# Gated-delta and attention mixing, retention, convolution and feed-forward layers

A Trainium2 kernel in Tile, and a series of changes to it. Each change is traced through the code, then its result is given.

The kernel holds 256 tokens of width 1024 in `x` and runs one layer after another on it, with every large product done as three matmuls on high and low float32r parts. `load_w` brings weights in on nc.sync, rounds them to H on nc.scalar and takes L as the remainder on nc.vector. The gated-delta part inverts 64-row unit triangles: 16-row blocks by a substitution on `tb`, passed through the DRAM tiles td and ud, then two merge levels with `units`. Meanwhile the generator `fill` supplies projections and attention steps, which calls to `go` draw between the steps of the main line. Tile orders the engines by tracked accesses and hands out slots per tag, and `after` adds ordering edges on one engine where a key is present in `last`.

## The inputs

The reference program's inputs, by name, type and shape:

~~~text
x: float32 [1, 256, 1024]
w_in: float32 [1, 1024, 3600]
w_out: float32 [1, 1024, 1024]
conv_w: float32 [1, 4, 1536]
A_log: float32 [1, 8]
dt_bias: float32 [1, 8]
gdn_norm_w: float32 [1, 64]
rel_bias: float32 [8, 32]
pre_mix_norm: float32 [1, 1024]
post_mix_norm: float32 [1, 1024]
pre_mlp_norm: float32 [1, 1024]
post_mlp_norm: float32 [1, 1024]
w_up: float32 [1, 1024, 4096]
w_down: float32 [1, 4096, 1024]
g_mix_2: float32 [1, 1024]
w_in_2: float32 [1, 1024, 11264]
w_conv_2: float32 [1, 3, 1024]
dec_f_2: float32 [1, 4]
dec_b_2: float32 [1, 4]
g_ret_2: float32 [1, 2048]
w_a_out_2: float32 [1, 1024, 1024]
w_r_out_2: float32 [1, 2048, 1024]
w_o_2: float32 [1, 1024, 1024]
g_ffn_2: float32 [1, 1024]
w_ff_gate_2: float32 [1, 1024, 2816]
w_ff_up_2: float32 [1, 1024, 2816]
w_ff_down_2: float32 [1, 2816, 1024]
g_final_2: float32 [1024]
~~~

## The kernel

This version passes the check below. Parts that the changes do not touch are left out, as marked.

~~~python
import math
from contextlib import ExitStack, contextmanager
import numpy as np
import concourse.bass as bass
import concourse.tile as tile
from concourse import mybir
from concourse._compat import with_exitstack
from concourse.masks import make_identity
F32 = mybir.dt.float32
F32R = mybir.dt.float32r
AF = mybir.ActivationFunctionType
ALU = mybir.AluOpType
AX = mybir.AxisListType
PSUM = bass.MemoryType.PSUM
S = 256
D = 1024
NH = 8
EPS = 1e-6
NEG = -1e30
FF1 = 4096
FF2 = 2816
FUSED = (1,)
OFF = (4, 3)
WT0 = 6
TAIL_DOWN = ((0, 5), (1, 5))
TAIL_FF = 5
TAIL_A = ((0, 4), (1, 4))
TAIL_R = ((0, 3), (1, 3))
TAIL_O = ((0, 5), (1, 5))
YR_OFF = 1
WBUFS = 6
RBUFS = 3
GATE_H = ("sq", "xh", "xh", None, "ln")
GATE_L = ("xs", "xl", "xl", None, "g")
TAIL = 4
FILL = (1.3, 2.6, 3.9, 7.8, 1.3, 2.6, 1.3, 3.9, 3.9, 2.6, 2.6, 7.8, 2.6, 7.8)
BANKS = {"mm": 3, "sd": 3, "at": 2}
SLOTS = {"t": 20, "g": 26, "j": 2, "n": 4, "h": 5, "k": 8}
def shape_constants():
# ... lines 40 to 58 left out
    items["eye16"] = np.tile((np.arange(16)[:, None] == np.arange(16)[None, :]).reshape(1, 256), (128, 1))
# ... lines 60 to 84 left out
CONST, COFF = shape_constants()
NMIX = COFF["cos"][0] // 512
@with_exitstack
def body(ctx: ExitStack, tc: tile.TileContext, I: dict, cst: bass.AP, out: bass.AP, dbg=None):
    nc = tc.nc
    P = 128
    def dump(name, ap):
        if dbg is not None:
            dbg(name, ap)
    const = ctx.enter_context(tc.tile_pool(name="const", bufs=1))
    wpool = ctx.enter_context(tc.tile_pool(name="wpool", bufs=1))
    xpool = ctx.enter_context(tc.tile_pool(name="xpool", bufs=1))
    small = ctx.enter_context(tc.tile_pool(name="small", bufs=3))
    psum = ctx.enter_context(tc.tile_pool(name="psum", bufs=1, space=PSUM))
    dram = ctx.enter_context(tc.tile_pool(name="dram", bufs=1, space=bass.MemoryType.DRAM))
    uid = [0]
    def nm(s):
        uid[0] += 1
        return f"{s}_{uid[0]}"
    def T2(name, dt=F32, shape=None, tag="t"):
        return xpool.tile(shape or [P, 512], dt, tag=tag, name=nm(name), bufs=SLOTS[tag])
    def G2(name, dt=F32, shape=None):
        return T2(name, dt, shape, "g")
    def T1(name, tag="h"):
        return xpool.tile([P, 256], F32, tag=tag, name=nm(name), bufs=SLOTS[tag])
    def sm(name, n):
        return small.tile([P, n], F32, tag=f"{name}{n}", name=nm(name))
    def bank(tag):
        return psum.tile([P, 512], F32, tag=tag, name=nm(tag), bufs=BANKS[tag])
    def mmps():
        return bank("mm")
    def sdps():
        return bank("sd")
    def atps():
        return bank("at")
    def act(o, i, f, **kw):
        nc.scalar.activation(o, i, f, **kw)
    def tt(o, a, b, op, eng=None):
        (eng or nc.vector).tensor_tensor(o, a, b, op=op)
    def stt(o, a, s, b, op0, op1):
        nc.vector.scalar_tensor_tensor(o, a, s, b, op0=op0, op1=op1)
    MUL, ADD, SUB, MAX = ALU.mult, ALU.add, ALU.subtract, ALU.max
    ones = const.tile([P, P], F32, name="ones")
    nc.vector.memset(ones, 1.0)
    act(ones[:, 0:1], ones[:, 0:1], AF.Square)
    x = xpool.tile([P, 2, D], F32, tag="x", name="x")
    xin = I["x"][0].rearrange("(t p) d -> p t d", p=P)
    def load_x(t):
        for gs in (slice(0, 512), slice(512, D)):
            nc.sync.dma_start(x[:, t, gs], xin[:, t, gs])
    load_x(0)
    last, started = {}, []
    @contextmanager
    def after(what):
        if what in last:
            with tc.issue_after(last[what].ins):
                yield
        else:
            yield
    def row_bcast(name, eng=None):
        a = I[name]
        h = [xpool.tile([P, 512], F32, tag="wb", name=nm("wb"), bufs=4) for _ in range(2)]
        with after("pow"):
            for i in range(2):
                (eng or nc.gpsimd).dma_start(h[i], bass.AP(tensor=a.tensor, offset=a.offset + i * 512,
                                                           ap=[[0, P], [1, 512]]))
        return h
    load_x(1)
    wb_pre = row_bcast("pre_mix_norm", nc.sync)
    ident = const.tile([P, P], F32, name="ident")
    make_identity(nc, ident)
    neghalf = const.tile([P, 32], F32, name="neghalf")
    nc.gpsimd.memset(neghalf, -0.5)
    zero = const.tile([P, 256], F32, name="zero")
    nc.gpsimd.memset(zero, 0.0)
    CT = {}
    def load_consts(first, n):
        for i in range(first, first + n):
            CT[i] = T2("cs") if i else C0
            with after("pow"):
                nc.gpsimd.dma_start(CT[i], cst[:, i * 512:(i + 1) * 512])
    def C(name):
        o, w = COFF[name]
        return CT[o // 512][:, o % 512:o % 512 + w]
    def load_w(w, k0, nk, c0, ncol):
        raw = wpool.tile([P, nk, ncol], F32, tag="raw", name=nm("raw"), bufs=RBUFS)
        nc.sync.dma_start(raw, w[k0 * P:(k0 + nk) * P, c0:c0 + ncol].rearrange("(k p) n -> p k n", p=P))
        H = wpool.tile([P, nk, ncol], F32R, tag="wh", name=nm("wh"), bufs=WBUFS)
        L = wpool.tile([P, nk, ncol], F32R, tag="wl", name=nm("wl"), bufs=WBUFS)
        n = len(started)
        started.append(1)
        with after(GATE_H[n] if n < len(GATE_H) else None):
            act(H, raw, AF.Copy)
        with after(GATE_L[n] if n < len(GATE_L) else None):
            tt(L, raw, H.bitcast(F32), SUB)
        return H, L
    def mm(o, a, b, start=True, stop=True):
        nc.tensor.matmul(o, a, b, start=start, stop=stop)
    def mm3(o, lh, ll, rh, rl, start, stop):
        mm(o, lh, rh, start, False)
        mm(o, lh, rl, False, False)
        mm(o, ll, rh, False, stop)
    class Chan:
        def __init__(self, n, name, tags="tt"):
            self.h, self.l = [], []
            self.grow(n, name, tags)
        def grow(self, n, name, tags):
            self.h += [T2(name + "h", F32R, [P, 2, S], tags[0]) for _ in range(n // 2)]
            self.l += [T2(name + "l", F32R, [P, 2, S], tags[1]) for _ in range(n // 2)]
        def at(self, k, t=None):
            s = slice(0, S) if t is None else slice(t * P, (t + 1) * P)
            return self.h[k // 2][:, k % 2, s], self.l[k // 2][:, k % 2, s]
    def gemm_tok_steps(w, c0, X, evac):
        ps = [mmps() for _ in range(2)]
        for q in range(4):
            H, L = load_w(w, 2 * q, 2, c0, 512)
            for t in range(2):
                for k in range(2):
                    kk = 2 * q + k
                    mm3(ps[t], *X.at(kk, t), H[:, k, :], L[:, k, :], kk == 0, kk == 7)
            if q == 3:
                for t in range(2):
                    evac(t, ps[t])
            yield 2.6
    later = []
    def put_off(f, n):
        later.append([n, f])
    def piece():
        for it in list(later):
            it[0] -= 1
            if it[0] <= 0:
                later.remove(it)
                it[1]()
    def gemm_ch_steps(w, c0, X, evac):
        ps = mmps()
        for f in range(2):
            H, L = load_w(w, 0, 8, c0 + f * P, P)
            o = ps[:, f * 256:(f + 1) * 256]
            for k in range(8):
                XH, XL = X.at(k)
                mm(o, H[:, k, :], XH, k == 0, False)
                mm(o, H[:, k, :], XL, False, False)
                last["step"] = nc.tensor.matmul(o, L[:, k, :], XH, start=False, stop=k == 7)
            if f == 1:
                evac(ps)
            piece()
            yield 2.6
    def gemm_tok(*a):
        for _ in gemm_tok_steps(*a):
            pass
    def gemm_ch(*a):
        for _ in gemm_ch_steps(*a):
            pass
    GS = [slice(0, 512), slice(512, D)]
    class GemmK:
        def __init__(self, w, nk, quarters=False):
            self.w, self.nk, self.k, self.ps, self.held = w, nk, 0, None, {}
            self.cols = GS + [slice(512, 768), slice(768, D)]
            self.parts = ((0, 1), (0, 2, 3) if quarters else (0, 1))
        def load(self, kk):
            if self.ps is None:
                self.ps = [[mmps(), mmps()], [mmps(), atps()]]
                if len(self.parts[1]) == 3:
                    self.ps[1].extend((self.ps[1][1], sdps()))
            if kk not in self.held:
                self.held[kk] = load_w(self.w, kk, 1, 0, D)
            return self.held[kk]
        def use(self, X, kk, t, g):
            H, L = self.load(kk)
            gs = self.cols[g]
            mm3(self.ps[t][g][:, :gs.stop - gs.start], *X.at(kk, t), H[:, 0, gs], L[:, 0, gs],
                kk == 0, kk == self.nk - 1)
        def rows(self, X, t, ks, by_half=False):
            for kk in ks:
                self.load(kk)
            for kk, g in ([(kk, g) for g in self.parts[t] for kk in ks] if by_half
                          else [(kk, g) for kk in ks for g in self.parts[t]]):
                self.use(X, kk, t, g)
        def step(self, X):
            for t in range(2):
                self.rows(X, t, (self.k,))
            self.k += 1
        def finish(self, X, tail=((0, TAIL), (1, TAIL))):
            while self.k < self.nk - sum(c for t, c in tail if t == 0):
                self.step(X)
            at = [self.k, self.k]
            for n, (t, c) in enumerate(tail):
                ks = range(at[t], at[t] + c)
                at[t] += c
                self.rows(X, t, ks, at[t] == self.nk)
            return self.ps
    def gemm_k(w, nk, X, *a):
        return GemmK(w, nk).finish(X, *a)
    def gemm_head(groups, X):
        ps = [[None] * 2 for _ in groups]
        def use(gr, q, t, H, L):
            if q == 0:
                ps[gr][t] = atps() if (gr, t) == (0, 1) else mmps()
            for k in range(2):
                kk = 2 * q + k
                mm3(ps[gr][t], *X.at(kk, t), H[:, k, :], L[:, k, :], kk == 0, kk == 7)
            if q == 3:
                groups[gr][2](t, ps[gr][t])
            piece()
        chunks = [(gr, q) for gr in range(2) for q in range(4)]
        for part in (chunks[:6], chunks[6:]):
            W = [load_w(groups[gr][0], 2 * q, 2, groups[gr][1], 512) for gr, q in part]
# ... lines 292 to 294 left out
    def rstd(o, ss, n, dim):
        ms = sm("ms", n)
        nc.vector.tensor_scalar(ms, ss, 1.0 / dim, EPS, op0=MUL, op1=ADD)
        tt(o, ms, neghalf[:, :n], ALU.pow, nc.gpsimd)
# ... lines 299 to 311 left out
    def rms_of(srcs, gate="xs"):
        ss = sm("ss", 2)
        for i in range(2):
            last["sq"] = nc.scalar.activation(T2("junk", tag="j"), srcs[i], AF.Square, scale=1.0 / 32, accum_out=ss[:, i:i + 1])
        ms, r = sm("ms", 1), sm("r", 1)
        with after(gate):
            stt(ms, ss[:, 0:1], EPS, ss[:, 1:2], ADD, ADD)
        last["pow"] = nc.gpsimd.tensor_tensor(r, ms, neghalf[:, :1], op=ALU.pow)
        return r
    def rms_row(xt, wb, fused=False, gate="xs"):
        xs = [T2("xs", tag="n") for _ in range(2)]
        if not fused:
            for i in range(2):
                tt(xs[i], xt[:, GS[i]], wb[i], MUL)
        r = rms_of([xt[:, gs] for gs in GS], gate)
        for i in range(2):
            if fused:
                last["xs"] = nc.vector.scalar_tensor_tensor(xs[i], xt[:, GS[i]], r, wb[i], op0=MUL, op1=MUL)
            else:
                last["xs"] = nc.vector.tensor_scalar(xs[i], xs[i], r, None, op0=MUL)
        return xs
    def rms_T(xt, wb, X, t):
        row_T(rms_row(xt, wb, t in FUSED), X, t)
    def row_T(row, X, t):
        for i, xs in enumerate(row):
            ps = atps() if i else sdps()
            for k in range(4):
                nc.tensor.transpose(ps[:, k * P:(k + 1) * P], xs[:, k * P:(k + 1) * P], ident)
            split_T(ps, X, 4 * i, t)
    def post_norm_add(ps, wb, xt):
        r = rms_of(ps)
        tmp = [T2("pw", tag="n") for _ in range(2)]
        for i in range(2):
            tt(tmp[i], ps[i], wb[i], MUL)
        for i in range(2):
            stt(xt[:, GS[i]], tmp[i], r, xt[:, GS[i]], MUL, ADD)
    xr = [rms_row(x[:, t, :], wb_pre, True, None) for t in range(2)]
    C0 = T2("cs")
    X = Chan(8, "xT")
    for t in range(2):
        row_T(xr[t], X, t)
        last[f"xh{t}"], last[f"xl{t}"] = last["xh"], last["xl"]
    rows = const.tile([P, P], F32, name="rows")
    nc.gpsimd.memset(rows, 0.0)
    gnw_ = I["gdn_norm_w"]
    with after("pow"):
        nc.gpsimd.dma_start(rows[0:48, :], I["conv_w"][0].rearrange("j (f p) -> (j f) p", p=P))
        nc.gpsimd.dma_start(rows[48:72, :], I["w_conv_2"][0].rearrange("j (f p) -> (j f) p", p=P))
        nc.gpsimd.dma_start(rows[72:88, :], I["g_ret_2"][0].rearrange("(f p) -> f p", p=P))
        nc.gpsimd.dma_start(rows[88:89, :], bass.AP(tensor=gnw_.tensor, offset=gnw_.offset, ap=[[0, 2], [1, 64]]))
    chan = const.tile([P, P], F32, name="chan")
    tap1 = lambda j, f: chan[:, j * 12 + f:j * 12 + f + 1]
# ... lines 364 to 366 left out
    def head_scalars(names):
        h = const.tile([P, 8 * 2 if names[0] == "A_log" else 8], F32, name=nm("hs"))
        w = h.shape[1] // 2
        with after("pow"):
            for i, n in enumerate(names):
                a = I[n]
                nc.gpsimd.dma_start(h[:, i * w:(i + 1) * w], bass.AP(tensor=a.tensor, offset=a.offset, ap=[[0, P], [1, w]]))
        return h
    hs = head_scalars(("A_log", "dt_bias"))
    load_consts(0, NMIX)
    def log1p_exp_neg_abs(src, n):
        a, u, w, l, d, rw = (sm("lp" + c, n) for c in "auwldr")
        act(a, src, AF.Abs)
        act(u, a, AF.Exp, scale=-1.0)
        nc.vector.tensor_scalar(w, u, 1.0, None, op0=ADD)
        last["ln"] = nc.scalar.activation(l, w, AF.Ln)
        stt(d, w, -1.0, u, ADD, SUB)
        nc.vector.reciprocal(rw, w)
        tt(d, d, rw, MUL)
        tt(l, l, d, SUB)
        return l
    w_in = I["w_in"][0]
    def h8(ap):
        return ap.rearrange("p (h d) -> p h d", h=8)
    def a4(ap):
        return ap.rearrange("p (a n) -> p a n", a=4)
    def hb(ap):
        return ap[:, :, None].to_broadcast([P, 8, 64])
    def cb(name):
        return C(name)[:, None, :].to_broadcast([P, 8, 64])
    def pe(ap, e):
        return ap.rearrange("p (a e d) -> p a e d", a=4, e=2)[:, :, e, :]
    Y, Z, V = [None] * 6, [None] * 2, [None] * 2
    QT, KT = [None] * 2, [None] * 2
    BIAS, LG, PT = {}, {}, {}
    mix = Chan(0, "mix")
    def qkv(i):
        def conv_evac(ps):
# ... lines 405 to 408 left out
            for j in range(2):
                act(a[j], xp[j], AF.Copy, scale=tap1(3, 2 * i + j))
            for tap, sh in ((2, 1), (1, 2), (0, 3)):
                for j in range(2):
# ... lines 413 to 417 left out
    def att_in(i):
        def qk_evac(ps):
            s_ = T2("aqk")
            act(s_, ps, AF.Copy)
            (QT if i < 2 else KT)[i % 2] = s_.rearrange("p (a n) -> p a n", a=2)
        yield from gemm_ch_steps(w_in, 256 * i, X, qk_evac)
    def z_in():
        def z_evac(t, ps):
            Z[t] = T2("z")
            act(Z[t], ps, AF.Silu)
        yield from gemm_tok_steps(w_in, 3072, X, z_evac)
    def v_in():
        def v_evac(t, ps):
            V[t] = T2("av")
            act(V[t], ps, AF.Copy)
        yield from gemm_tok_steps(w_in, 1024, X, v_evac)
    vd = dram.tile([8, 512], F32, name="vd")
    def bias_in():
        relT = const.tile([32, 8], F32, name="relT")
        with after("pow"):
            nc.gpsimd.dma_start(relT, I["rel_bias"].rearrange("h b -> b h"))
        vps = sdps()
        mm(vps[:8, :256], relT, C("hot")[:32, :])
        vec = T2("vec", tag="j")
        nc.gpsimd.memset(vec, NEG)
        nc.vector.tensor_copy(vec[:8, 127:383], vps[:8, :256])
        nc.sync.dma_start(vd, vec[:8, :])
    def bias_tile(a, e):
        v = vd[:, :]
        b = T2("bias")
        nc.sync.dma_start(b, bass.AP(tensor=v.tensor, offset=v.offset + (4 * a + e) * 512,
                                       ap=[[1, P], [1024, 2], [1, 256]]))
        BIAS[a, e] = b.rearrange("p (a k) -> p a k", a=2)[:, :, ::-1]
    def logits(a, e):
        er = slice(e * 64, (e + 1) * 64)
        pl0, pl1 = atps(), atps()
        for j in range(2):
            q_, k_ = QT[a][er, j, :], KT[a][er, j, :]
            mm(pl0[:, j * P:(j + 1) * P], q_[:, 0:P], k_[:, 0:P])
            mm(pl1[:, j * S:(j + 1) * S], q_[:, P:S], k_)
        bs = BIAS[a, e]
        lg0, lg1 = T1("lg0", "k"), T2("lg1")
        l0 = lg0.rearrange("p (j k) -> p j k", j=2)
        l1 = lg1.rearrange("p (j k) -> p j k", j=2)
        stt(l0, pl0[:, 0:S].rearrange("p (j k) -> p j k", j=2), 0.125, bs[:, :, P:S], MUL, ADD)
        stt(l1, pl1.rearrange("p (j k) -> p j k", j=2), 0.125, bs, MUL, ADD)
        nm_, sm_, rs_ = sm("nmx", 4), sm("sme", 4), sm("rse", 4)
        nc.vector.tensor_reduce(nm_[:, 0:2], l0, axis=AX.X, op=MAX, negate=True)
        nc.vector.tensor_reduce(nm_[:, 2:4], l1, axis=AX.X, op=MAX, negate=True)
        for j in range(2):
            act(l0[:, j, :], l0[:, j, :], AF.Exp, bias=nm_[:, j:j + 1], accum_out=sm_[:, j:j + 1])
            act(l1[:, j, :], l1[:, j, :], AF.Exp, bias=nm_[:, 2 + j:3 + j], accum_out=sm_[:, 2 + j:3 + j])
        nc.vector.reciprocal(rs_, sm_)
        for j in range(2):
            nc.vector.tensor_scalar(l0[:, j, :], l0[:, j, :], rs_[:, j:j + 1], None, op0=MUL)
            nc.vector.tensor_scalar(l1[:, j, :], l1[:, j, :], rs_[:, 2 + j:3 + j], None, op0=MUL)
        LG[a, e] = l0, l1
        yield 1.3
    def probs_T(a, e):
        l0, l1 = LG[a, e]
        pt0, pt1 = T2("pt0"), T1("pt1", "k")
        pp, pp1 = atps(), atps()
        for j in range(2):
            nc.tensor.transpose(pp[:, j * S:j * S + P], l0[:, j, :], ident)
            nc.tensor.transpose(pp[:, j * S + P:(j + 1) * S], l1[:, j, 0:P], ident)
            nc.tensor.transpose(pp1[:, j * P:(j + 1) * P], l1[:, j, P:S], ident)
        act(pt0, pp, AF.Copy)
        act(pt1, pp1[:, 0:S], AF.Copy)
        PT[a, e] = pt0.rearrange("p (j n) -> p j n", j=2), pt1.rearrange("p (j n) -> p j n", j=2)
        yield 0.7
    def att_out(a):
        mix.grow(2, "mix", "tt")
        po = atps()
        for j in range(2):
            for e in range(2):
                er = slice(e * 64, (e + 1) * 64)
                h = 2 * (2 * a + j) + e
                hc = slice(h * 64, (h + 1) * 64)
                mm(po[er, j * S:(j + 1) * S], V[0][:, hc], PT[a, e][0][:, j, :], True, False)
                mm(po[er, j * S + P:(j + 1) * S], V[1][:, hc], PT[a, e][1][:, j, :], False, True)
        act(mix.h[a], po.rearrange("p (j n) -> p j n", j=2), AF.Copy)
        tt(mix.l[a], po.rearrange("p (j n) -> p j n", j=2), mix.h[a].bitcast(F32), SUB)
        dump(f"oatt{a}", mix.h[a].bitcast(F32).rearrange("p j n -> p (j n)"))
        yield 2.0
    def fill():
        yield from qkv(2)
        yield from qkv(3)
        yield "k"
        yield from qkv(0)
        bias_in()
        yield from qkv(1)
        yield "q"
        yield from qkv(4)
        yield from qkv(5)
        yield "v"
        bias_tile(0, 0)
        yield from att_in(0)
        yield from att_in(2)
        yield from logits(0, 0)
        bias_tile(0, 1)
        yield from att_in(1)
        yield from logits(0, 1)
        bias_tile(1, 0)
        yield from z_in()
        yield "z"
        yield from probs_T(0, 0)
        yield from att_in(3)
        yield from logits(1, 0)
        bias_tile(1, 1)
        yield from probs_T(0, 1)
        yield from v_in()
        yield from logits(1, 1)
        yield from att_out(0)
        yield from probs_T(1, 0)
        yield from w_out_steps(2)
        yield from probs_T(1, 1)
        yield from att_out(1)
    side, passed = fill(), set()
    def go(what):
        while what not in passed if isinstance(what, str) else what > 0:
            c = next(side, None)
            if c is None:
                return
            if isinstance(c, str):
                passed.add(c)
            elif not isinstance(what, str):
                what -= c
    wout = GemmK(I["w_out"][0], 8)
    def w_out_steps(upto):
        while wout.k < upto:
            wout.step(mix)
            yield 2.6
    H, L = load_w(w_in, 0, 8, 3584, 16)
    pab = sdps()
    for k in range(8):
        XH, XL = X.at(k)
        mm(pab[:16, :S], H[:, k, :], XH, k == 0, False)
        mm(pab[:16, :S], H[:, k, :], XL, False, False)
        last["pab"] = nc.tensor.matmul(pab[:16, :S], L[:, k, :], XH, start=False, stop=k == 7)
    go(FILL[0])
    abT = T1("abT")
    last["ab"] = nc.vector.tensor_copy(abT[:16, :S], pab[:16, :S])
    with after("pab"):
        pc = sdps()
        nc.tensor.transpose(pc[:, :P], rows, ident)
    nc.vector.tensor_copy(chan, pc[:, :P])
    pab2 = sdps()
    for t in range(2):
        nc.tensor.transpose(pab2[:, t * 16:(t + 1) * 16], abT[:16, t * P:(t + 1) * P], ident[:16, :16])
    ab = sm("ab", 32)
    nc.vector.tensor_copy(ab, pab2[:, :32])
    ab = ab.rearrange("p (t c) -> p t c", t=2)
    nA = sm("nA", 8)
    with after("xh"):
        act(nA, hs[:, 0:8], AF.Exp)
    xa = sm("xa", 16)
    tt(xa.rearrange("p (t h) -> p t h", t=2), ab[:, :, 0:8], hs[:, None, 8:16].to_broadcast([P, 2, 8]), ADD)
    beta = sm("beta", 16)
    act(beta.rearrange("p (t h) -> p t h", t=2), ab[:, :, 8:16], AF.Exp, scale=-1.0)
    nc.vector.tensor_scalar(beta, beta, 1.0, None, op0=ADD)
    nc.vector.reciprocal(beta, beta)
    sp = log1p_exp_neg_abs(xa, 16)
    stt(sp, xa, 0.0, sp, MAX, ADD)
    g = sm("g", 16)
    last["g"] = nc.vector.scalar_tensor_tensor(
        g.rearrange("p (t h) -> p t h", t=2), sp.rearrange("p (t h) -> p t h", t=2), -1.0,
        nA[:, None, :].to_broadcast([P, 2, 8]), op0=MUL, op1=MUL)
    dump("g", g)
    dump("beta", beta)
    go("k")
    def tile_h(ap, t):
        return ap[:, t * 8:(t + 1) * 8]
    R1 = [G2("R1") for _ in range(2)]
    for t in range(2):
        tt(h8(R1[t]), hb(tile_h(g, t)), cb("tri"), MUL)
    gm = sm("gm", 32)
    tt(gm.rearrange("p (t c h) -> p t c h", t=2, c=2),
       g.rearrange("p (t h) -> p t h", t=2)[:, :, None, :].to_broadcast([P, 2, 2, 8]),
       C("chunk")[:, None, :, None].to_broadcast([P, 2, 2, 8]), MUL)
    EU, EB, EA = [], [], []
    for t in range(2):
        px = sdps()
        mm(px, C("ones_bd"), R1[t], True, False)
        mm(h8(px), C("ntri"), hb(tile_h(g, t)), False, True)
        ea = G2("ea")
        act(ea, px, AF.Abs)
        EA.append(ea)
    pg = sdps()
    mm(pg[:, 0:16], C("ntri"), g)
    mm(pg[:, 16:32], C("aft"), g)
    mm(pg[:, 32:64], ones, gm)
    go(FILL[1])
    def tok_major(i0, t):
        ps = sdps()
        for f in range(4):
            nc.tensor.transpose(ps[:, f * P:(f + 1) * P], Y[i0 + f // 2][:, f % 2, t * P:(t + 1) * P], ident)
        return ps
    def inv_norm(p_, name):
        sq = G2("sq")
        act(sq, p_, AF.Square)
        ss = sm("ss" + name, 8)
        nc.vector.tensor_reduce(ss, h8(sq), axis=AX.X, op=ADD)
        r = sm("rn" + name, 8)
        rstd(r, ss, 8, 1.0)
        return r
    def turned(src):
        ps = sdps()
        for a in range(4):
            nc.tensor.transpose(ps[:, a * P:(a + 1) * P], src[:, a * P:(a + 1) * P], ident)
        return ps
    def pair_products(kt, rt, out, scale):
        ga = sdps(), sdps()
        for c in range(2):
            cr = slice(c * 64, (c + 1) * 64)
            for a in range(4):
                for e in range(2):
                    er = slice(e * 64, (e + 1) * 64)
                    mm(ga[e][cr, a * 64:(a + 1) * 64], a4(kt)[er, a, cr], a4(rt)[er, a, cr])
        for e in range(2):
            tt(pe(out, e), a4(ga[e][:, 0:256]), pe(scale, e), MUL)
    UN, BS = 64 * 65, 16 * 65
    md, td, ud = (dram.tile([128, BS], F32, name=n) for n in ("md", "td", "ud"))
    def in_units(d, t, c):
        d = d[:, :]
        return bass.AP(tensor=d.tensor, offset=d.offset + (16 * t + c) * UN, ap=[[64, 64], [2 * UN, 8], [1, 64]])
    def in_blocks(d):
        d = d[:, :]
        return bass.AP(tensor=d.tensor, offset=d.offset, ap=[[BS, P], [64, 16], [1, 16]])
    KBE, KD, KT_, MM, BL = [], [], [], [], []
    for d in (td, ud):
        nc.sync.dma_start(d[:, :].rearrange("p (r n) -> p r n", r=5),
                          zero[:, None, :208].to_broadcast([P, 5, 208]))
    pk = [tok_major(2, t) for t in range(2)]
    rk = [inv_norm(pk[t], "k") for t in range(2)]
    go(FILL[2])
    kn = [G2("kn") for t in range(2)]
    for t in range(2):
        tt(h8(kn[t]), h8(pk[t]), hb(rk[t]), MUL)
    for t in range(2):
        kt = G2("kt")
        tn = turned(kn[t])
        act(kt, tn, AF.Copy)
        KT_.append(kt)
    for t in range(2):
        ee = G2("ee")
        act(ee, EA[t], AF.Exp, scale=-1.0)
        eb = G2("eb")
        tt(h8(eb), h8(ee), hb(tile_h(beta, t)), MUL, nc.gpsimd)
        eu = G2("eu")
        tt(h8(eu), h8(ee), cb("tri"), MUL, nc.gpsimd)
        EU.append(eu)
        EB.append(eb)
        dump(f"eu{t}", eu)
    EC, ER, GL, FB = sm("ec", 16), sm("er", 16), sm("gl", 32), sm("fb", 16)
# ... lines 672 to 674 left out
    tt(FB, beta, EC, MUL)
    go(FILL[3])
    for t in range(2):
        m = G2("m")
        pair_products(KT_[t], KT_[t], m, EB[t])
        MM.append(m)
        for c in range(2):
            nc.sync.dma_start(in_units(md, t, c), h8(m)[c * 64:(c + 1) * 64])
        dump(f"kn{t}", kn[t])
        dump(f"m{t}", m)
    def units(ps, lhs, rhs):
        for h in range(8):
            for c in range(2):
                cr, hc = slice(c * 64, (c + 1) * 64), slice(h * 64, (h + 1) * 64)
                mm(ps[cr, hc], lhs(cr, hc), rhs(cr, hc))
    for t in range(2):
        kbe, kd = G2("kbe"), G2("kd")
        tt(h8(kbe), h8(kn[t]), hb(tile_h(FB, t)), MUL, nc.gpsimd)
        tt(h8(kd), h8(kn[t]), hb(tile_h(ER, t)), MUL, nc.gpsimd)
        KBE.append(kbe)
        KD.append(kd)
    go("q")
    go(FILL[4])
    VB, AT, QDT = [], [], []
    pq = [tok_major(0, t) for t in range(2)]
    rq = [inv_norm(pq[t], "q") for t in range(2)]
    tb_, ub_, mb_, tmp_ = (T1(n) for n in ("tb", "ub", "mb", "tmpb"))
    tb, ub, mb, tmp = (z_.rearrange("p (i j) -> p i j", i=16) for z_ in (tb_, ub_, mb_, tmp_))
    nc.gpsimd.tensor_copy(tb_, C("eye16"))
    nc.sync.dma_start(mb, in_blocks(md))
    for j in range(15):
        n, w = 15 - j, j + 1
        tt(tmp[:, :n, :w], mb[:, j + 1:, j:j + 1].to_broadcast([P, n, w]),
           tb[:, j:j + 1, :w].to_broadcast([P, n, w]), MUL, nc.gpsimd)
        tt(tb[:, j + 1:, :w], tb[:, j + 1:, :w], tmp[:, :n, :w], SUB, nc.gpsimd)
    last["sub"] = nc.gpsimd.tensor_copy(ub, tb.rearrange("p i j -> p j i"))
    nc.sync.dma_start(in_blocks(td), tb)
    nc.sync.dma_start(in_blocks(ud), ub)
    for t in range(2):
        bl = []
        for s in (16, 32):
            b = G2("b")
            with after("sub"):
                tt(h8(b), h8(MM[t]), cb(f"lev{s}"), MUL, nc.gpsimd)
            bl.append(b)
        BL.append(bl)
    go(FILL[5])
    qn, qd = [G2("qn") for t in range(2)], [G2("qd") for t in range(2)]
    for t in range(2):
        fq, fqd = sm("fq", 8), sm("fqd", 8)
        nc.vector.tensor_scalar(fq, rq[t], 0.125, None, op0=MUL)
        tt(fqd, fq, tile_h(EC, t), MUL)
        tt(h8(qn[t]), h8(pq[t]), hb(fq), MUL)
        tt(h8(qd[t]), h8(pq[t]), hb(fqd), MUL)
        dump(f"qn{t}", qn[t])
    qt = []
    for t in range(2):
        qt.append(G2("qt"))
        tn = turned(qn[t])
        act(qt[t], tn, AF.Copy)
        QDT.append(G2("qdt"))
        tn = turned(qd[t])
        act(QDT[t], tn, AF.Copy)
    go(FILL[6])
    for t in range(2):
        at = G2("at")
        pair_products(KT_[t], qt[t], at, EU[t])
        AT.append(at)
        dump(f"at{t}", at)
    go("v")
    go(FILL[7])
    for t in range(2):
        vb = G2("vb")
        tv = tok_major(4, t)
        tt(h8(vb), h8(tv), hb(beta[:, t * 8:(t + 1) * 8]), MUL)
        VB.append(vb)
    go(FILL[8])
    U, T = [None] * 2, [None] * 2
    for t in range(2):
        T[t], U[t] = G2("T"), G2("U")
        for d, o in ((ud, U[t]), (td, T[t])):
            for c in range(2):
                nc.sync.dma_start(h8(o)[c * 64:(c + 1) * 64], in_units(d, t, c))
        dump(f"u16{t}", U[t])
    go(FILL[9])
    for si, s in enumerate((16, 32)):
        q, pt = [None] * 2, [None] * 2
        for t in range(2):
            ps = sdps()
            b, u0 = BL[t][si], U[t]
            units(ps, lambda cr, hc: b[cr, hc], lambda cr, hc: u0[cr, hc])
            q[t] = G2("Q")
            act(q[t], ps, AF.Copy)
        go(FILL[10])
        tn = [None] * 2
        for t in range(2):
            qq, t0 = q[t], T[t]
            if s < 32:
                pt = sdps()
                units(pt, lambda cr, hc: qq[cr, hc], lambda cr, hc: t0[cr, hc])
                tn[t] = G2("T")
                tt(tn[t], t0, pt, SUB)
        for t in range(2):
            qq, t0, u0 = q[t], T[t], U[t]
            pu = sdps()
            units(pu, lambda cr, hc: t0[cr, hc], lambda cr, hc: qq[cr, hc])
            U[t] = G2("U")
            tt(U[t], u0, pu, SUB)
        T = tn
        go(FILL[11])
    for t in range(2):
        dump(f"u{t}", U[t])
    USB, WT = [], []
    for t in range(2):
        pu = sdps()
        units(pu, lambda cr, hc: U[t][cr, hc], lambda cr, hc: VB[t][cr, hc])
        us = G2("us")
        act(us, pu, AF.Copy)
        wt = G2("wt")
        for c in range(2):
            cr = slice(c * 64, (c + 1) * 64)
            pw = sdps()
            for h in range(8):
                hc = slice(h * 64, (h + 1) * 64)
                e, a = h % 2, h // 2
                mm(pw[e * 64:(e + 1) * 64, a * 64:(a + 1) * 64], KBE[t][cr, hc], U[t][cr, hc])
            act(wt[:, c * 256:(c + 1) * 256], pw[:, :256], AF.Copy)
        USB.append(us)
        WT.append(wt.rearrange("p (c a n) -> p c a n", c=2, a=4))
        dump(f"us{t}", us)
        dump(f"wt{t}", wt)
    go("z")
    mixg = Chan(4, "mixg", "gg")
    ST = [G2("st") for _ in range(2)]
    for s_ in ST:
        nc.gpsimd.memset(s_, 0.0)
    def gdn_out(t, po):
        sq = G2("sq")
        act(sq, po, AF.Square)
        ss = sm("oss", 8)
        nc.vector.tensor_reduce(ss, h8(sq), axis=AX.X, op=ADD)
        ro = sm("ro", 8)
        rstd(ro, ss, 8, 64)
        og = G2("og")
        tt(h8(og), h8(po), hb(ro), MUL)
        tt(og, og, Z[t], MUL)
        dump(f"og{t}", og)
# ... lines 822 to 825 left out
    for t in range(2):
        po = sdps()
        vn = USB[t]
        for c in range(2):
            n = 2 * t + c
            cr = slice(c * 64, (c + 1) * 64)
            So, Sn = ST[(n + 1) % 2], ST[n % 2]
            if n > 0:
                pw = sdps()
                for a in range(4):
                    ac = slice(a * P, (a + 1) * P)
                    mm(pw[cr, ac], WT[t][:, c, a, :], So[:, ac])
                tt(vn[cr, :], vn[cr, :], pw[cr, :], SUB)
                go(FILL[12])
                next(late, None)
            if n < 3:
                pst = sdps()
                for a in range(4):
                    ac = slice(a * P, (a + 1) * P)
                    mm(pst[:, ac], KD[t][cr, ac], vn[cr, ac])
                for e in range(2):
                    er = slice(e * 64, (e + 1) * 64)
                    dv = lambda ap: ap[er, :].rearrange("p (a e d) -> p a e d", a=4, e=2)[:, :, e, :]
                    if n == 0:
                        nc.vector.tensor_copy(dv(Sn), dv(pst))
                    else:
                        glv = GL[er, t * 16 + c * 8:t * 16 + (c + 1) * 8].rearrange("p (a e) -> p a e", e=2)[:, :, e:e + 1]
                        tt(dv(Sn), dv(So), glv.to_broadcast([64, 4, 64]), MUL, nc.gpsimd)
                        tt(dv(Sn), dv(Sn), dv(pst), ADD)
            for a in range(4):
                ac = slice(a * P, (a + 1) * P)
                if n > 0:
                    mm(po[cr, ac], QDT[t][:, a * P + c * 64:a * P + (c + 1) * 64], So[:, ac], True, False)
# ... lines 859 to 875 left out
    X = Chan(8, "xT")
# ... lines 877 to 882 left out
    def up_tok(c):
        def evac(t, ps):
            r, hf = G2("relu"), G2("hf")
            act(r, ps, AF.Relu)
            stt(hf, ps, 0.0, r, MAX, MUL)
            put_off(lambda: split_T(turned(hf), hid, 4 * c, t), OFF[0] + t)
        return I["w_up"][0], 512 * c, evac
    gemm_head([up_tok(0), up_tok(1)], X)
    for i in range(4, 16):
        def up_evac(ps, i=i):
            r, hf = G2("relu"), G2("hf")
            act(r, ps, AF.Relu)
            stt(hf, ps, 0.0, r, MAX, MUL)
            hv = hf.rearrange("p (j n) -> p j n", j=2)
            act(hid.h[i], hv, AF.Copy)
            tt(hid.l[i], hv, hid.h[i].bitcast(F32), SUB)
# ... lines 899 to 904 left out
    DEC = []
# ... lines 906 to 913 left out
    X = Chan(8, "xT")
# ... lines 915 to 919 left out
    VH = [[None] * 4 for _ in range(2)]
    VL = [[None] * 4 for _ in range(2)]
    def v_in2(h):
        def evac(t, ps):
            VH[t][h], VL[t][h] = G2("vh", F32R), G2("vl", F32R)
            act(VH[t][h], ps, AF.Copy)
            tt(VL[t][h], ps, VH[t][h].bitcast(F32), SUB)
        return w2, 5120 + 512 * h, evac
    gemm_head([v_in2(0), v_in2(1)], X)
    def cos2(n):
        return C(n)[:, None, :].to_broadcast([P, 2, S])
    QR, KR = [], []
# ... lines 932 to 947 left out
    PH, PL = [], []
# ... lines 949 to 962 left out
    RN = [[None] * 4 for _ in range(2)]
# ... lines 964 to 995 left out
        def sw_evac(t, ps, h=h):
            s_ = G2("sw")
            act(s_, ps, AF.Silu)
            tt(RN[t][h], RN[t][h], s_, MUL)
# ... lines 1000 to 1004 left out
    for i in range(4):
        xc = G2("xc")
        gemm_ch(w2, 256 * i, X, lambda ps: act(xc, ps, AF.Copy))
        u = xpool.tile([P, 2, S + 2], F32, tag="cu", name=nm("cu"), bufs=2)
# ... lines 1009 to 1020 left out
        def gb_evac(ps, i=i, acc=acc):
            yf = G2("cy")
            tt(yf, ps, acc, MUL)
            yv = yf.rearrange("p (j n) -> p j n", j=2)
            act(cv.h[i], yv, AF.Copy)
            tt(cv.l[i], yv, cv.h[i].bitcast(F32), SUB)
            dump(f"cy{i}", yf)
        gemm_ch(w2, 1024 + 256 * i, X, gb_evac)
    GT = [[None] * 4 for _ in range(2)]
    for i in range(4):
        def gate_evac(t, ps, i=i):
            GT[t][i] = G2("gt")
            act(GT[t][i], ps, AF.Tanh, scale=0.5)
        gemm_tok(w2, 9216 + 512 * i, X, gate_evac)
    ps = gemm_k(I["w_a_out_2"][0], 8, cv, TAIL_A)
    MA = [[None] * 2 for _ in range(2)]
# ... lines 1037 to 1053 left out
    X = Chan(8, "xT")
# ... lines 1055 to 1061 left out
    SG = [None] * 2
    def gate_tok(t, ps):
        SG[t] = G2("sg")
        act(SG[t], ps, AF.Silu)
    def ff_tok(t, ps):
        hf = G2("hf")
        tt(hf, ps, SG[t], MUL)
        put_off(lambda: split_T(turned(hf), hid, 0, t), OFF[1] + t)
# ... lines 1070 to 1073 left out
        def ff_evac(ps, i=i, sg=sg):
            hf = G2("hf")
            tt(hf, ps, sg, MUL)
            hv = hf.rearrange("p (j n) -> p j n", j=2)
            act(hid.h[i], hv, AF.Copy)
            tt(hid.l[i], hv, hid.h[i].bitcast(F32), SUB)
# ... lines 1080 to 1110 left out
_INS = [
# ... lines 1112 to 1115 left out
_OUTS = [((1, 256, 1024), "float32")]
def kernel(**inputs):
# ... lines 1118 to 1124 left out
    for name in _INS:
        a = _np.ascontiguousarray(inputs[name])
        arrays[f"in_{name}_dram"] = a
        args[name] = nc.dram_tensor(f"in_{name}_dram", a.shape, _mybir.dt.from_np(a.dtype), kind="ExternalInput").ap()
    arrays["in_const_dram"] = CONST
    cst = nc.dram_tensor("in_const_dram", CONST.shape, F32, kind="ExternalInput").ap()
    outs = [
        nc.dram_tensor(f"out_{i}_dram", shape, _mybir.dt.from_np(_np.dtype(dtype)), kind="ExternalOutput").ap()
# ... lines 1133 to 1140 left out
~~~

## The check

Each version is built for the chip and then run in the instruction-level simulator with its race detector on. The run must end, and the outputs must be finite and agree with the reference within bounds. A version can fail by a data race (a PSUM bank conflict among them), a semaphore race, a deadlock, NaN or inf, wrong values, a read of memory that it has not written, or a refusal by the build. The simulator fills memory that was never written with NaN and refuses most reads of bytes that still belong to an earlier tile. Tile gives a tile its slot at its first write; tiles of one tag take their slots in the order in which the code first writes them, while other ready work may be reordered; a deadlock over slots is found when the kernel is built.

## Change 1, to the kernel above

~~~diff
--- before.py
+++ after.py
@@ -448,13 +448,24 @@
         nc.sync.dma_start(b, bass.AP(tensor=v.tensor, offset=v.offset + (4 * a + e) * 512,
                                        ap=[[1, P], [1024, 2], [1, 256]]))
         BIAS[a, e] = b.rearrange("p (a k) -> p a k", a=2)[:, :, ::-1]
+    LP = {}
+    def logits_mm(a):
+        pl0, pl1 = atps(), (atps(), mmps())
+        for lo in (True, False):
+            for j in range(2):
+                for e in range(2):
+                    er = slice(e * 64, (e + 1) * 64)
+                    q_, k_ = QT[a][er, j, :], KT[a][er, j, :]
+                    if lo:
+                        mm(pl0[:, e * S + j * P:e * S + (j + 1) * P], q_[:, 0:P], k_[:, 0:P])
+                    else:
+                        mm(pl1[e][:, j * S:(j + 1) * S], q_[:, P:S], k_)
+        for e in range(2):
+            LP[a, e] = pl0[:, e * S:(e + 1) * S], pl1[e]
     def logits(a, e):
-        er = slice(e * 64, (e + 1) * 64)
-        pl0, pl1 = atps(), atps()
-        for j in range(2):
-            q_, k_ = QT[a][er, j, :], KT[a][er, j, :]
-            mm(pl0[:, j * P:(j + 1) * P], q_[:, 0:P], k_[:, 0:P])
-            mm(pl1[:, j * S:(j + 1) * S], q_[:, P:S], k_)
+        if e == 0:
+            logits_mm(a)
+        pl0, pl1 = LP[a, e]
         bs = BIAS[a, e]
         lg0, lg1 = T1("lg0", "k"), T2("lg1")
         l0 = lg0.rearrange("p (j k) -> p j k", j=2)
@@ -513,20 +524,20 @@
         bias_tile(0, 0)
         yield from att_in(0)
         yield from att_in(2)
+        bias_tile(0, 1)
         yield from logits(0, 0)
-        bias_tile(0, 1)
+        yield from logits(0, 1)
         yield from att_in(1)
-        yield from logits(0, 1)
         bias_tile(1, 0)
         yield from z_in()
         yield "z"
         yield from probs_T(0, 0)
         yield from att_in(3)
+        bias_tile(1, 1)
         yield from logits(1, 0)
-        bias_tile(1, 1)
+        yield from logits(1, 1)
         yield from probs_T(0, 1)
         yield from v_in()
-        yield from logits(1, 1)
         yield from att_out(0)
         yield from probs_T(1, 0)
         yield from w_out_steps(2)
~~~

The change computes the logits matmuls of both e values together in logits_mm, with one pl0 bank shared by the pair and one pl1 bank taken from mmps, and reorders the fill steps to match. Two things are to be checked: whether every "t", "at" and "mm" tile can get its slot in the new order, and whether matmuls reading different partition halves may write pl0's bank back to back.

`logits_mm` takes two "at" banks, `pl0` and `pl1[0]`, and one "mm" bank, `pl1[1]`, where `BANKS` allows 2 and 3. `att_in(2)` empties its bank in `qk_evac`, and `wout` takes banks only from `w_out_steps(2)` on. Each `logits` call still takes one "t" tile, `lg1`, and the four `lg0` and four `pt1` tiles fit the eight "k" slots. The reordering does not decide the outcome.

`pl0` is [128, 512] in F32, so 2 KiB per partition: one bank. With `lo` true and j = 0, e = 0 reads `QT[a]` and `KT[a]` at partitions 0 to 63 and writes columns 0 to 127. The next matmul, e = 1, reads partitions 64 to 127 and writes columns 256 to 383 on the same 128 output partitions. Both follow each other on nc.tensor with no wait between them.

The start partitions 0 and 64 make these two row tiles, which the array runs concurrently. The Trainium skill's PSUM page says that such writes into one bank and quadrant collide, with an error from four columns up. Each writes 128 columns, so this is a race on the chip too.

Verdict: it fails with a data race.

Result: the version failed with a data race.

~~~text
PsumBankConflict: PSUM bank conflict (core 0): PE WRITE(at_213_1132) and the earlier PE WRITE(at_213_1132) both use PSUM bank 3, partitions 0-31, and nothing orders them: the earlier instruction is PE instruction #492 and engine PE is only synchronized with PE instructions through #491. PSUM collision: two Tensor Engine matmuls from different row tiles (stationary operands at SBUF partitions 0 and 64, tiling mode 64x128) write the same PSUM bank quadrant (partitions 0-127 and 0-127) without ordering. The PE array runs different row tiles of one tiling mode concurrently; on trn2 this is NRT error 1004 (PSUM_COLLISION) at 4 or more fp32 columns per matmul and silently wrong sums at 1-2 columns. Order the two with a semaphore wait, or put them on different banks. (neuron-cc's scheduler fences such pairs, in a pass concourse does not run; Tile serializes the accesses to each PSUM bank.)
[cut]
~~~

## Change 2, to the kernel above

This one passes the check and is taken as given; a later change starts from it.

~~~diff
--- before.py
+++ after.py
@@ -175,8 +175,8 @@
         started.append(1)
         with after(GATE_H[n] if n < len(GATE_H) else None):
             act(H, raw, AF.Copy)
-        with after(GATE_L[n] if n < len(GATE_L) else None):
-            tt(L, raw, H.bitcast(F32), SUB)
+        with after(GATE_L[n] if n < len(GATE_L) else "sub"):
+            last["wl"] = nc.vector.tensor_tensor(L, raw, H.bitcast(F32), op=SUB)
         return H, L
     def mm(o, a, b, start=True, stop=True):
         nc.tensor.matmul(o, a, b, start=start, stop=stop)
~~~

## Change 3, to the kernel above

~~~diff
--- before.py
+++ after.py
@@ -756,7 +756,6 @@
             for c in range(2):
                 nc.sync.dma_start(h8(o)[c * 64:(c + 1) * 64], in_units(d, t, c))
         dump(f"u16{t}", U[t])
-    go(FILL[9])
     for si, s in enumerate((16, 32)):
         q, pt = [None] * 2, [None] * 2
         for t in range(2):
~~~

The change removes go(FILL[9]), so the fill steps it drew between the loads of T and U and the first units products are drawn by later go calls. Two things are to be checked: whether every fill result, Z and mix among them, is still produced before the code that reads it, and whether the shifted order of first writes still lets every tile get its slot.

`go(FILL[9])` only advanced the generator `side`. The later `go(FILL[10])`, `go(FILL[11])` and `go("z")` advance the same one, so steps are traced later and none is dropped. LG, PT, V and mix are read by later steps of `fill` itself: `att_out(0)` grows `mix.h[0]` before `w_out_steps(2)` reads k = 0 and 1, both in that tile. Z is read in `gdn_out`, which is defined below `go("z")`, and that call draws until `z_in` has ended. Production therefore still precedes these reads.

Counting the yields, the first `go(FILL[12])` ends on the last step of `v_in` with or without the line, so the tracing differs only up to there. From the removed line to that call, the printed main line first writes Q, T, U, us, wt and st in "g", and banks in "sd". The steps of `fill` left after "v" write "t", "k", "at", "mm", the weight tags and three small tags of their own. `bias_in`, which uses "sd" and "j", lies before "q", already passed.

No tag is in both lists, so the order of first writes within each tag is unchanged. The main line's reads of Y, in `tok_major(4, t)`, and of the `lev` constants stand above the removed line, so no release of theirs moves behind a delayed step.

Verdict: it passes the check.

Result: the version passed the check.

## Change 4, on top of change 2

~~~diff
--- before.py
+++ after.py
@@ -702,20 +702,11 @@
     tb, ub, mb, tmp = (z_.rearrange("p (i j) -> p i j", i=16) for z_ in (tb_, ub_, mb_, tmp_))
     nc.gpsimd.tensor_copy(tb_, C("eye16"))
     nc.sync.dma_start(mb, in_blocks(md))
-    for j in range(15):
-        n, w = 15 - j, j + 1
-        tt(tmp[:, :n, :w], mb[:, j + 1:, j:j + 1].to_broadcast([P, n, w]),
-           tb[:, j:j + 1, :w].to_broadcast([P, n, w]), MUL, nc.gpsimd)
-        tt(tb[:, j + 1:, :w], tb[:, j + 1:, :w], tmp[:, :n, :w], SUB, nc.gpsimd)
-    last["sub"] = nc.gpsimd.tensor_copy(ub, tb.rearrange("p i j -> p j i"))
-    nc.sync.dma_start(in_blocks(td), tb)
-    nc.sync.dma_start(in_blocks(ud), ub)
     for t in range(2):
         bl = []
         for s in (16, 32):
             b = G2("b")
-            with after("sub"):
-                tt(h8(b), h8(MM[t]), cb(f"lev{s}"), MUL, nc.gpsimd)
+            tt(h8(b), h8(MM[t]), cb(f"lev{s}"), MUL, nc.gpsimd)
             bl.append(b)
         BL.append(bl)
     go(FILL[5])
@@ -749,6 +740,16 @@
         tt(h8(vb), h8(tv), hb(beta[:, t * 8:(t + 1) * 8]), MUL)
         VB.append(vb)
     go(FILL[8])
+    go(FILL[9])
+    for j in range(15):
+        n, w = 15 - j, j + 1
+        with after("wl"):
+            tt(tmp[:, :n, :w], mb[:, j + 1:, j:j + 1].to_broadcast([P, n, w]),
+               tb[:, j:j + 1, :w].to_broadcast([P, n, w]), MUL)
+        last["sub"] = nc.vector.tensor_tensor(tb[:, j + 1:, :w], tb[:, j + 1:, :w], tmp[:, :n, :w], op=SUB)
+    nc.sync.dma_start(in_blocks(td), tb)
+    act(ub, tb.rearrange("p i j -> p j i"), AF.Copy)
+    nc.sync.dma_start(in_blocks(ud), ub)
     U, T = [None] * 2, [None] * 2
     for t in range(2):
         T[t], U[t] = G2("T"), G2("U")
@@ -756,7 +757,6 @@
             for c in range(2):
                 nc.sync.dma_start(h8(o)[c * 64:(c + 1) * 64], in_units(d, t, c))
         dump(f"u16{t}", U[t])
-    go(FILL[9])
     for si, s in enumerate((16, 32)):
         q, pt = [None] * 2, [None] * 2
         for t in range(2):
~~~

The change moves the 15-step substitution from nc.gpsimd to nc.vector, after go(FILL[9]), copies ub on nc.scalar, and gates the loop's multiplies with after("wl"). Two things are to be checked: whether the edges through last["wl"] and last["sub"], taken with the slot waits, form no cycle, and whether the loads into T and U read td and ud only after the moved stores.

The multiplies, the `tb` subtracts and the L subtracts are all on nc.vector, so both keys give real edges. No `load_w` lies inside the loop, so all 15 multiplies point at one L subtract traced before it. Each `load_w` traced after the loop points at the j = 14 subtract. An earlier L waits for one of six "wl" slots, freed by matmuls of earlier loads, and none of those reads `tb`, T or U. The loop waits for `mb` and for the copy of `C("eye16")`, neither of which needs a later load. The four block tiles and `abT` fit the five "h" slots. Every edge leads back in code order, so no circle closes.

The zero fill of td and ud is traced first, then the store of `tb`, the `act` into `ub` behind the last subtract, and the store of `ub`. The loads through `in_units(d, t, c)` come after these. Tile tracks the `act` on `ub`, and the stores and loads on the same two DRAM tiles, so T and U read finished blocks. The loop has the same indices and the same two operations for each j, so the values stay.

Verdict: it passes the check.

Result: the version passed the check.

## Change 5, on top of change 4

~~~diff
--- before.py
+++ after.py
@@ -175,8 +175,8 @@
         started.append(1)
         with after(GATE_H[n] if n < len(GATE_H) else None):
             act(H, raw, AF.Copy)
-        with after(GATE_L[n] if n < len(GATE_L) else "sub"):
-            last["wl"] = nc.vector.tensor_tensor(L, raw, H.bitcast(F32), op=SUB)
+        with after(GATE_L[n] if n < len(GATE_L) else None):
+            tt(L, raw, H.bitcast(F32), SUB)
         return H, L
     def mm(o, a, b, start=True, stop=True):
         nc.tensor.matmul(o, a, b, start=start, stop=stop)
~~~

The change takes the after("sub") gate off the later L subtracts in load_w and no longer records last["wl"]. Two things are to be checked: whether after("wl") in the substitution loop is valid with no "wl" entry in last, and whether the loop on tb and tmp and the subtracts into L give right values in any order on nc.vector that their data dependencies allow.

`after` tests `if what in last` and otherwise yields with no edge. The only line that stored `last["wl"]` is the one replaced, so `after("wl")` takes the plain branch and the 15 multiplies are traced without an edge. `after(None)` does the same in `load_w`, since None is never a key. `last["sub"]` is still stored, but no `after("sub")` is left to read it. The five entries of `GATE_L` apply as they did.

In the loop, multiply j reads `mb` and row j of `tb` and writes `tmp`. Subtract j reads `tmp` and writes rows j+1 to 15 of `tb`. Multiply j+1 reads row j+1, so it must follow subtract j, and its write of `tmp` must follow that subtract's read. Tile tracks both, which makes the 30 instructions one chain.

An L subtract reads `raw` and H and writes L, all in `wpool`, while `tb`, `mb` and `tmp` are "h" tiles of `xpool`. The two groups share no byte and no slot. Any mixture of them on nc.vector gives the same `tb` and the same L.

Verdict: it passes the check.

Result: the version passed the check.

## Change 6, on top of change 4

~~~diff
--- before.py
+++ after.py
@@ -702,6 +702,14 @@
     tb, ub, mb, tmp = (z_.rearrange("p (i j) -> p i j", i=16) for z_ in (tb_, ub_, mb_, tmp_))
     nc.gpsimd.tensor_copy(tb_, C("eye16"))
     nc.sync.dma_start(mb, in_blocks(md))
+    for j in range(15):
+        n, w = 15 - j, j + 1
+        tt(tmp[:, :n, :w], mb[:, j + 1:, j:j + 1].to_broadcast([P, n, w]),
+           tb[:, j:j + 1, :w].to_broadcast([P, n, w]), MUL, nc.gpsimd)
+        tt(tb[:, j + 1:, :w], tb[:, j + 1:, :w], tmp[:, :n, :w], SUB, nc.gpsimd)
+    last["sub"] = nc.gpsimd.tensor_copy(ub, tb.rearrange("p i j -> p j i"))
+    nc.sync.dma_start(in_blocks(td), tb)
+    nc.sync.dma_start(in_blocks(ud), ub)
     for t in range(2):
         bl = []
         for s in (16, 32):
~~~

The change adds the substitution loop on nc.gpsimd, with its copy into ub and its stores to td and ud, ahead of the BL multiplies, and keeps the later nc.vector loop. Two things are to be checked: whether the later stores to td and ud land after the added ones and before the loads into T and U, and whether tb holds C("eye16") when the nc.vector loop starts.

The added nc.gpsimd loop stores `tb` and `ub` to td and ud. The nc.vector loop further down stores the same two tiles again through the same `in_blocks` patterns, and the loads into T and U are traced after that. Tile tracks these accesses, so the second stores follow the first and the loads follow the second. The first place is ordered, and T and U receive whatever the second loop leaves.

`nc.gpsimd.tensor_copy(tb_, C("eye16"))` appears once, above the added loop. That loop turns the identity in `tb` into the inverse of the unit triangle, by subtracting multiples of row j from the rows below it. Nothing writes the identity back, so the nc.vector loop starts from that inverse.

With m for `mb[:, 1, 0]`, the first pass leaves 0 - m·1 = -m at row 1, column 0. Step j = 0 of the second pass has w = 1 and n = 15, and row 0 of `tb` still holds 1 in column 0, so m is subtracted again and the entry becomes -2m. Each block ends as the inverse applied twice. `units` builds U from these blocks, and the results are wrong.

Verdict: it gives wrong values.

Result: the version gave wrong values.

~~~text
output 0 (1, 256, 1024): relative error 2.403e-01 (under 2e-2 is asked for); farthest at (0, 218, 1002): 0.43665826320648193 for -1.3173860311508179
~~~
